# A change to a kernel

A Trainium2 kernel in Tile for eight cores. Each change is traced through the code before it is run; then its result is given, and at the end why.

## The inputs

From the reference program:

~~~python
D_MODEL = 1024
BATCH = 1
SEQ = 1024
DEPTH = 1
GDN_HEADS = 4
GDN_HEAD_DIM = 128
GDN_WIDTH = GDN_HEADS * GDN_HEAD_DIM
CONV_WIDTH = 4
CHUNK = 64
SWA_HEADS = 8
SWA_HEAD_DIM = 64
SWA_WIDTH = SWA_HEADS * SWA_HEAD_DIM
DILATED_PATTERNS = ((128, 1), (512, 4), (2048, 16))
NUM_BUCKETS = 32
MAX_DISTANCE = 2048
MIX_WIDTH = GDN_WIDTH + SWA_WIDTH
IN_SIZES = (GDN_WIDTH, GDN_WIDTH, GDN_WIDTH, GDN_WIDTH, GDN_HEADS, GDN_HEADS,
            SWA_WIDTH, SWA_WIDTH, SWA_WIDTH)
IN_COLS = sum(IN_SIZES)
D_FF = ((-(-8 * D_MODEL // 3)) + 255) // 256 * 256
RMS_EPS = 1e-6
kernel_name = 'hybrid_gdn_dilated_swa_block'
_drawn_inputs = setup_float32
def setup_float32(seed: int = 0) -> dict:
    key = jax.random.key(0)
    ks = jax.random.split(key, 16)
    f32 = jnp.float32
    nrm = lambda k_, shape, scale: jax.random.normal(k_, shape, f32) * scale
    dt = jnp.exp(jax.random.uniform(ks[4], (DEPTH, GDN_HEADS), f32, math.log(1e-3), math.log(1e-1)))
    return {
        'x': nrm(ks[0], (BATCH, SEQ, D_MODEL), 1.0),
        'w_in': nrm(ks[1], (DEPTH, D_MODEL, IN_COLS), D_MODEL ** -0.5),
        'conv_w': nrm(ks[2], (DEPTH, CONV_WIDTH, 3 * GDN_WIDTH), CONV_WIDTH ** -0.5),
        'a_log': jnp.log(jax.random.uniform(ks[3], (DEPTH, GDN_HEADS), f32, 1.0, 16.0)),
        'dt_bias': dt + jnp.log(-jnp.expm1(-dt)),
        'onorm_g': 1.0 + nrm(ks[5], (DEPTH, GDN_HEAD_DIM), 0.1),
        'rel_bias': nrm(ks[6], (NUM_BUCKETS, SWA_HEADS), 0.2),
        'w_out': nrm(ks[7], (DEPTH, MIX_WIDTH, D_MODEL), MIX_WIDTH ** -0.5),
        'g_mix_pre': 1.0 + nrm(ks[8], (DEPTH, D_MODEL), 0.1),
        'g_mix_post': 1.0 + nrm(ks[9], (DEPTH, D_MODEL), 0.1),
        'w_gate': nrm(ks[10], (DEPTH, D_MODEL, D_FF), D_MODEL ** -0.5),
        'w_up': nrm(ks[11], (DEPTH, D_MODEL, D_FF), D_MODEL ** -0.5),
        'w_down': nrm(ks[12], (DEPTH, D_FF, D_MODEL), D_FF ** -0.5),
        'g_ffn_pre': 1.0 + nrm(ks[13], (DEPTH, D_MODEL), 0.1),
        'g_ffn_post': 1.0 + nrm(ks[14], (DEPTH, D_MODEL), 0.1),
    }
def setup_float32(seed=0):
    import zlib
    import numpy as np
    out = dict(_drawn_inputs(seed))
    spreads = {}
    factors = {}
    for name, (base, spread) in spreads.items():
        noise = np.random.default_rng([zlib.crc32(name.encode()), seed]).standard_normal(out[name].shape)
        drawn = base * np.exp(spread * noise) if base else spread * noise
        out[name] = __import__('jax').numpy.asarray(drawn.astype(out[name].dtype))
    for name, factor in factors.items():
        out[name] = (out[name] * factor).astype(out[name].dtype)
    return out
def setup_inputs():
    return {k: jnp.asarray(v).astype(jnp.bfloat16) for k, v in setup_float32(0).items()}
~~~

## The kernel

This version passes the check below.

~~~python
from contextlib import ExitStack
import math
import ml_dtypes
import numpy as np
from concourse import bass, mybir
from concourse.libnrt import get_dma_mask_from_physical, logical_to_physical_core_id, PhysicalAddress
F32 = mybir.dt.float32
BF16 = mybir.dt.bfloat16
AF = mybir.ActivationFunctionType
ALU = mybir.AluOpType
AX = mybir.AxisListType
NEG = -1.0e30
GROUPS = [list(range(8))]
def input_shard_spec():
    return {}
def _bucket(dist):
    d = np.maximum(dist, 1).astype(np.float32)
    log_b = 16 + (np.log(d / np.float32(16)) / np.float32(math.log(2048 / 16)) * np.float32(16)).astype(np.int32)
    return np.where(dist < 16, dist, np.minimum(log_b, 31))
def _bias_onehot():
    oh = np.zeros((33, 2048), np.float32)
    def put(col, x, dil, step):
        ok = x >= 0 and x % step == 0 and x // step <= 128
        if ok:
            oh[int(_bucket(np.array([x // step * dil]))[0]), col] = 1.0
        else:
            oh[32, col] = NEG
    for y in range(383):
        put(y, y - 127, 1, 1)
        put(384 + y, 255 - y, 1, 1)
        put(768 + y, y - 127, 4, 1)
        put(1152 + y, 255 - y, 4, 1)
    for y in range(255):
        put(1536 + y, y - 127, 16, 2)
        put(1792 + y, 127 - y, 16, 2)
    return oh
def _consts():
    i = np.arange(128)
    parts = {}
    parts["ident"] = np.eye(128)
    parts["flip"] = np.eye(128)[::-1]
    same = (i[:, None] // 16) == (i[None, :] // 16)
    parts["m16"] = -1.0 * (same & (i[:, None] > i[None, :]))
    parts["m16t"] = -1.0 * (same & (i[:, None] < i[None, :]))
    for b in (16, 32, 64):
        blk = (i[:, None] // (2 * b)) == (i[None, :] // (2 * b))
        parts["mb%d" % b] = -1.0 * (blk & (i[:, None] % (2 * b) < b) & (i[None, :] % (2 * b) >= b))
    for r in range(4):
        parts["p2_%d" % r] = (i[None, :] == (4 * (i[:, None] % 32) + r)) * 1.0
    for r in range(8):
        parts["p3_%d" % r] = (i[None, :] == (8 * (i[:, None] % 16) + r)) * 1.0
    parts["lb2"] = (i[:, None] // 32 == np.arange(4)[None, :]) * 1.0
    parts["lb3"] = (i[:, None] // 16 == np.arange(8)[None, :]) * 1.0
    parts["U"] = (i[:, None] <= i[None, :]) * 1.0
    parts["cm"] = np.where(i[:, None] <= i[None, :], 0.0, NEG)
    order = ["ident", "U", "cm", "flip"]
    parts = {k: parts[k] for k in order + [k for k in parts if k not in order]}
    off, cols = {}, []
    at = 0
    for k, v in parts.items():
        off[k] = (at, v.shape[1])
        cols.append(v)
        at += v.shape[1]
    return off, np.concatenate(cols, 1).astype(ml_dtypes.bfloat16)
def kernel(tc, ins, outs):
    with ExitStack() as es:
        _kernel(tc, tc.nc, ins, outs, es)
def _kernel(tc, nc, ins, outs, es):
    out = outs[0]
    x, w_in, conv_w = ins["x"], ins["w_in"], ins["conv_w"]
    c_off, c_np = _consts()
    cd = nc.inline_tensor(c_np, name="cst_bf")
    ohd = nc.inline_tensor(_bias_onehot().astype(ml_dtypes.bfloat16), name="cst_oh")
    LNEXP = "natural_log_exp_and_others"
    mm = nc.tensor.matmul
    sb = es.enter_context(tc.tile_pool(name="sb", bufs=1))
    ps = es.enter_context(tc.tile_pool(name="ps", bufs=6, space=bass.MemoryType.PSUM))
    dr = es.enter_context(tc.tile_pool(name="dr", bufs=1, space=bass.MemoryType.DRAM))
    work_es = ExitStack()
    wk = work_es.enter_context(tc.tile_pool(name="wk", bufs=1))
    def psum(dt=F32, fill=False):
        if fill:
            return ps.tile([128, 512], dt, tag="pf", name="pf", bufs=2)
        return ps.tile([128, 512], dt, tag="ps", name="ps")
    def small(nm, w=8, dt=F32):
        return sb.tile([128, w], dt, name=nm)
    def tmp(nm, shape=(128, 4, 128), dt=BF16):
        return wk.tile(list(shape), dt, name=nm, tag="k1", bufs=10)
    kept_n = [0]
    def kept(nm, shape=(128, 8, 128), dt=BF16):
        kept_n[0] += 1
        return wk.tile(list(shape), dt, name=nm, tag="kp%d" % (kept_n[0] - 1))
    pid = nc.partition_id()
    head = pid % 4
    swa = pid // 4
    xt = [kept(f"xt{n}", (128, 1024)) for n in range(8)]
    kept_n[0] = 0
    cst = sb.tile([128, c_np.shape[1]], BF16, name="cst")
    C = lambda k: cst[:, c_off[k][0]:c_off[k][0] + c_off[k][1]]
    nc.scalar.dma_start(out=cst[:, 0:384], in_=cd[:, 0:384])
    for n in range(8):
        nc.sync.dma_start(out=xt[n][:], in_=x[0, n * 128:(n + 1) * 128, :])
    gpre = sb.tile([128, 8], BF16, name="gpre")
    nc.scalar.dma_start(out=gpre[:], in_=ins["g_mix_pre"][0, :].rearrange("(k p) -> p k", p=128))
    W = wk.tile([128, 8, 514], BF16, name="W", tag="W")
    wv = w_in[0, :, :].rearrange("(k p) c -> p k c", p=128)
    def wload(at, n, src):
        nc.sync.dma_start(out=W[:, :, at:at + n], in_=wv[:, :, bass.ds(src, n)])
    wload(0, 128, head * 128 + swa * 2056 + 512)
    rb = sb.tile([33, 2], BF16, name="rb")
    nc.vector.memset(rb[:], 1.0)
    nc.sync.dma_start(out=rb[0:32, :], in_=ins["rel_bias"][:, bass.ds(head * 2, 2)])
    wload(512, 1, head + 2048)
    wload(513, 1, head + 2052)
    wload(128, 128, head * 128 + swa * 2056)
    wload(256, 128, head * 128 + swa * 2056 + 1024)
    cw = sb.tile([128, 3, 4], BF16, name="cw")
    cv = conv_w[0, :, :].rearrange("j c -> c j")
    for s, o_ in enumerate((512, 0, 1024)):
        nc.sync.dma_start(out=cw[:, s, :], in_=cv[bass.ds(head * 128 + o_, 128), :])
    alog, dtb, ong = small("alog", 1, BF16), small("dtb", 1, BF16), small("ong", 1, BF16)
    nc.sync.dma_start(out=alog[:], in_=ins["a_log"][0, bass.ds(head, 1)].partition_broadcast(128))
    nc.sync.dma_start(out=dtb[:], in_=ins["dt_bias"][0, bass.ds(head, 1)].partition_broadcast(128))
    nc.sync.dma_start(out=ong[:], in_=ins["onorm_g"][0, :].unsqueeze(1))
    wload(384, 128, head * 128 + 1536)
    nc.sync.dma_start(out=cst[:, 384:], in_=cd[:, 384:])
    NF = 22
    wo = sb.tile([128, 8, 1024], BF16, name="wo")
    for r in range(8):
        nc.sync.dma_start(out=wo[:, r, :], in_=ins["w_out"][0, r * 128:(r + 1) * 128, :])
    ex = sb.tile([128, 2, 1024], BF16, name="ex")
    gffn = small("gffn", 8, BF16)
    nc.sync.dma_start(out=gffn[:], in_=ins["g_ffn_pre"][0, :].rearrange("(k p) -> p k", p=128))
    xr = ex[:, 0, :]
    nc.sync.dma_start(out=xr, in_=x[0, bass.ds(pid * 128, 128), :])
    gmix = ex[:, 1, :]
    nc.sync.dma_start(out=gmix, in_=ins["g_mix_post"][0, :].partition_broadcast(128))
    wg = sb.tile([128, 8, 2816], BF16, name="wg", tag="wg")
    wu = sb.tile([128, 8, 2816], BF16, name="wu")
    for k in range(8):
        nc.sync.dma_start(out=wg[:, k, :], in_=ins["w_gate"][0, k * 128:(k + 1) * 128, :])
        nc.sync.dma_start(out=wu[:, k, :], in_=ins["w_up"][0, k * 128:(k + 1) * 128, :])
    ident = C("ident")
    eps6, mhalf = small("eps6", 1), small("mhalf")
    nc.vector.memset(eps6[:], 1e-6)
    nc.vector.memset(mhalf[:], -0.5)
    ones_b = sb.tile([128, 128], BF16, name="ones_b")
    nc.vector.memset(ones_b[:], 1.0)
    def rsqrt_p(o, w):
        return nc.gpsimd.tensor_tensor(o, o, mhalf[:, 0:w], op=ALU.pow)
    def warm(n, rhs, fill=False):
        pt = psum(fill=fill)
        for _ in range(n):
            mm(pt[:, 0:rhs.shape[-1]], lhsT=ident, rhs=rhs, start=True, stop=True)
    warm(56, cst[:, 0:128])
    nc.scalar.preload_act_table_set(LNEXP)
    hT = wk.tile([128, 8, 1024], BF16, name="hT", tag="hT")
    ssx, gpre32 = small("ssx"), small("gpre32")
    pin = tc.keep_in_program_order
    dgr = []
    def square(n):
        jk = sb.tile([128, 1024], BF16, name="jk", tag="jk", bufs=2)
        rs = ssx[:, n:n + 1]
        if n % 2 == 0:
            pin(nc.scalar.activation(jk[:], xt[n][:], AF.Square, accum_out=rs))
        else:
            pin(nc.vector.scalar_tensor_tensor(jk[:], xt[n][:], 1.0, xt[n][:], op0=ALU.mult, op1=ALU.mult, accum_out=rs))
        pin(nc.gpsimd.tensor_scalar(rs, rs, 1.0 / 1024, 1e-6, op0=ALU.mult, op1=ALU.add))
        pin(rsqrt_p(rs, 1))
    def diag(n):
        d_ = sb.tile([128, 128], BF16, name="dr", tag="dr", bufs=8)
        pin(nc.vector.tensor_scalar(d_[:], ident, ssx[:, n:n + 1], None, op0=ALU.mult))
        dgr.append(d_)
    def transposes(hf):
        for k in range(8):
            pt = psum(fill=(k % 4 == 3))
            for q in range(4):
                mm(pt[:, q * 128:(q + 1) * 128], lhsT=xt[4 * hf + q][:, k * 128:(k + 1) * 128], rhs=dgr[4 * hf + q][:], start=True, stop=True)
            dst = hT[:, k, hf * 512:(hf + 1) * 512]
            if k % 2 == 0 or (hf == 0 and k == 7):
                nc.scalar.activation(dst, pt[:], AF.Copy, scale=gpre32[:, k:k + 1])
            else:
                nc.vector.tensor_scalar(dst, pt[:], gpre32[:, k:k + 1], None, op0=ALU.mult)
    pin(nc.vector.tensor_copy(gpre32[:], gpre[:]))
    for n in (0, 1):
        square(n)
    diag(0)
    for n in (2, 3):
        square(n)
    for n in (1, 2, 3):
        diag(n)
    for n in (4, 5):
        square(n)
    diag(4)
    for n in (6, 7):
        square(n)
    for n in (5, 6, 7):
        diag(n)
    transposes(0)
    transposes(1)
    pT = {}
    for s, nm in enumerate("kqv"):
        pT[nm] = wk.tile([128, 1027], BF16, name="pT" + nm)
        nc.gpsimd.memset(pT[nm][:, 0:3], 0.0)
    def proj(m, hf, fill=False):
        pt = psum(fill=fill)
        for k in range(8):
            mm(pt[:], lhsT=W[:, k, m * 128:(m + 1) * 128], rhs=hT[:, k, hf * 512:(hf + 1) * 512], start=(k == 0), stop=(k == 7))
        return pt
    def evac2(dst, pt, h):
        if h == 0:
            nc.scalar.copy(dst, pt)
        else:
            nc.vector.tensor_copy(dst, pt)
    ba = sb.tile([128, 8, 2], F32, name="ba")
    def proj_to(s, nm, fill=False, halves=(0, 1)):
        for hf in halves:
            pt = proj(s, hf, fill)
            evac2(pT[nm][:, 3 + hf * 512:515 + hf * 512], pt[:], hf)
    send = sb.tile([128, 8, 128], BF16, name="send")
    recv = sb.tile([128, 8, 128], BF16, name="recv")
    with tc.collective(replica_groups=GROUPS, shared_outs=[recv[:]], sems=1) as cc:
        with tc.If(pid < 4) as arm:
            kept_n[0] = 0
            cw32 = small("cw32", 12)
            nc.gpsimd.tensor_copy(cw32[:], cw[:].rearrange("p s j -> p (s j)"))
            dg = wk.tile([128, 12, 128], BF16, name="dg", tag="oh")
            for s in range(3):
                nc.gpsimd.tensor_tensor(dg[:, 4 * s:4 * s + 4, :], ident.unsqueeze(1).to_broadcast([128, 4, 128]),
                                        cw32[:, 4 * s:4 * s + 4].unsqueeze(2).to_broadcast([128, 4, 128]), op=ALU.mult)
            bap = psum()
            for hf in range(2):
                proj_to(0, "k", halves=(hf,))
                for n in range(4 * hf, 4 * hf + 4):
                    for k in range(8):
                        mm(bap[:, n * 2:n * 2 + 2], lhsT=hT[:, k, n * 128:(n + 1) * 128], rhs=W[:, k, 512:514],
                           start=(k == 0), stop=(k == 7))
            nc.vector.tensor_copy(ba[:], bap[:, 0:16].rearrange("p (n t) -> p n t", t=2))
            b_, a_ = ba[:, :, 0], ba[:, :, 1]
            e1, g = small("e1"), small("g")
            al32, dt32, nega, ong32 = small("al32", 1), small("dt32", 1), small("nega", 1), small("ong32", 1)
            nc.vector.tensor_copy(al32[:], alog[:])
            nc.vector.tensor_copy(dt32[:], dtb[:])
            nc.vector.tensor_copy(ong32[:], ong[:])
            z, az = small("z"), small("az")
            nc.vector.tensor_scalar(e1[:], b_, -40.0, None, op0=ALU.max)
            nc.vector.tensor_scalar(z[:], a_, dt32[:, 0:1], None, op0=ALU.add)
            nc.vector.tensor_scalar(az[:], z[:], -1.0, None, op0=ALU.mult)
            nc.vector.tensor_tensor(az[:], az[:], z[:], op=ALU.max)
            nc.scalar.activation(nega[:], al32[:], AF.Exp)
            nc.scalar.activation(az[:], az[:], AF.Exp, scale=-1.0)
            nc.scalar.activation(az[:], az[:], AF.Ln, bias=1.0)
            nc.scalar.activation(e1[:], e1[:], AF.Exp, scale=-1.0)
            nc.vector.tensor_scalar(nega[:], nega[:], -1.0, None, op0=ALU.mult)
            nc.vector.tensor_scalar(e1[:], e1[:], 1.0, None, op0=ALU.add)
            nc.vector.tensor_scalar(z[:], z[:], 0.0, None, op0=ALU.max)
            nc.vector.tensor_add(z[:], z[:], az[:])
            nc.vector.tensor_scalar(g[:], z[:], nega[:, 0:1], None, op0=ALU.mult)
            gh, gl = small("gh", 8, BF16), small("gl", 8, BF16)
            nc.vector.tensor_copy(gh[:], g[:])
            nc.vector.tensor_sub(gl[:], g[:], gh[:])
            U = C("U")
            pg = psum()
            mm(pg[:, 0:8], lhsT=U, rhs=gh[:], start=True, stop=False)
            mm(pg[:, 0:8], lhsT=U, rhs=gl[:], start=False, stop=True)
            mm(pg[:, 256:264], lhsT=ones_b[:], rhs=gh[:], start=True, stop=False)
            mm(pg[:, 256:264], lhsT=ones_b[:], rhs=gl[:], start=False, stop=True)
            gc, gt, ngc = small("gc"), small("gt"), small("ngc")
            nc.vector.tensor_scalar(ngc[:], pg[:, 0:8], -1.0, None, op0=ALU.mult)
            nc.vector.tensor_copy(gc[:], pg[:, 0:8])
            nc.vector.tensor_copy(gt[:], pg[:, 256:264])
            egc, ekd, ge = small("egc"), small("ekd"), small("ge")
            nc.vector.tensor_sub(ekd[:], gt[:], gc[:])
            nc.scalar.activation(egc[:], gc[:], AF.Exp)
            nc.scalar.activation(ekd[:], ekd[:], AF.Exp)
            nc.scalar.activation(ge[:], gt[:], AF.Exp)
            vsc = small("vsc")
            nc.gpsimd.tensor_tensor(vsc[:], e1[:], mhalf[:], op=ALU.pow)
            geI = kept("geI")
            nc.gpsimd.tensor_tensor(geI[:], ge[:].unsqueeze(2).to_broadcast([128, 8, 128]),
                                    ident.unsqueeze(1).to_broadcast([128, 8, 128]), op=ALU.mult)
            DT = kept("DT")
            last_exp = None
            for h in range(2):
                pt = psum()
                for n in range(4 * h, 4 * h + 4):
                    o = pt[:, (n % 4) * 128:(n % 4 + 1) * 128]
                    mm(o, lhsT=ident, rhs=C("cm"), start=True, stop=False)
                    mm(o, lhsT=gh[:, n:n + 1].to_broadcast([128, 128]), rhs=U, start=False, stop=False)
                    mm(o, lhsT=gl[:, n:n + 1].to_broadcast([128, 128]), rhs=U, start=False, stop=True)
                for n in range(4 * h, 4 * h + 4):
                    ai = nc.scalar.activation(DT[:, n, :], pt[:, (n % 4) * 128:(n % 4 + 1) * 128], AF.Exp, bias=ngc[:, n:n + 1])
                    tc.keep_in_program_order(ai)
            tok = {}
            def conv(s, nm, fill=False):
                tok[nm] = []
                for h in range(2):
                    pt = psum(fill=fill)
                    for n in range(4 * h, 4 * h + 4):
                        for j in range(4):
                            mm(pt[:, (n % 4) * 128:(n % 4 + 1) * 128], lhsT=pT[nm][:, n * 128 + j:n * 128 + j + 128],
                               rhs=dg[:, s * 4 + j, :], start=(j == 0), stop=(j == 3))
                    t = wk.tile([128, 4, 128], BF16, name="tok" + nm, tag="tok%s%d" % (nm, h))
                    ai = nc.scalar.activation(t[:].rearrange("p n c -> p (n c)"), pt[:], AF.Silu)
                    if s == 0 and h == 0:
                        tc.keep_in_program_order(ai)
                    tok[nm].append(t)
            ssk, ssq = small("ssk"), small("ssq")
            ksc, qsc, kgs, kds, qds = (small(n) for n in ("ksc", "qsc", "kgs", "kds", "qds"))
            kg, vt, kd, qd = kept("kg"), kept("vt"), kept("kd"), kept("qd")
            def scale_to(dst, src, sc, eng):
                for h in range(2):
                    if eng is nc.vector:
                        for q in range(4):
                            n = 4 * h + q
                            eng.tensor_scalar(dst(h)[:, q, :], src[h][:, q, :], sc[:, n:n + 1], None, op0=ALU.mult)
                    else:
                        tc.keep_in_program_order(eng.tensor_tensor(
                            dst(h), src[h][:], sc[:, 4 * h:4 * h + 4].unsqueeze(2).to_broadcast([128, 4, 128]), op=ALU.mult))
            def norm_scale(nm, ss, sc, mul_e1):
                ts = []
                for h in range(2):
                    cs = slice(4 * h, 4 * h + 4)
                    for q in range(4):
                        sq = sb.tile([128, 128], BF16, name="sq", tag="jk", bufs=2)
                        src, acc = tok[nm][h][:, q, :], ss[:, 4 * h + q:4 * h + q + 1]
                        if h == 1 and mul_e1:
                            nc.scalar.activation(sq[:], src, AF.Square, accum_out=acc)
                        else:
                            nc.vector.scalar_tensor_tensor(sq[:], src, 1.0, src, op0=ALU.mult, op1=ALU.mult, accum_out=acc)
                    if mul_e1:
                        nc.vector.scalar_tensor_tensor(sc[:, cs], ss[:, cs], 1e-6, e1[:, cs], op0=ALU.add, op1=ALU.mult)
                    else:
                        nc.vector.tensor_scalar(sc[:, cs], ss[:, cs], 1e-6, 128.0, op0=ALU.add, op1=ALU.mult)
                    tc.keep_in_program_order(rsqrt_p(sc[:, cs], 4))
                    if not mul_e1:
                        continue
                    t = wk.tile([128, 4, 128], BF16, name=nm + "t", tag="kt%d" % h)
                    for q in range(4):
                        nc.vector.tensor_scalar(t[:, q, :], tok[nm][h][:, q, :], sc[:, 4 * h + q:4 * h + q + 1], None, op0=ALU.mult)
                    ts.append(t)
                return ts
            conv(0, "k")
            kt = norm_scale("k", ssk, ksc, True)
            nc.vector.tensor_mul(kds[:], ksc[:], ekd[:])
            nc.vector.tensor_mul(kgs[:], ksc[:], egc[:])
            nc.vector.tensor_scalar(kgs[:], kgs[:], -1.0, None, op0=ALU.mult)
            fl = lambda ap: ap.rearrange("p n c -> p (n c)")
            def run(fn, dt=F32, fill=False):
                pts = []
                for h in range(2):
                    pt = psum(dt, fill)
                    for n in range(4 * h, 4 * h + 4):
                        fn(n, h, n % 4, pt[:, (n % 4) * 128:(n % 4 + 1) * 128])
                    pts.append(pt)
                return pts
            def take(nm, pts, dst=None, act=1):
                ts = []
                for h in range(2):
                    o = dst[:, 4 * h:4 * h + 4, :] if dst is not None else tmp(nm)[:]
                    evac2(fl(o), pts[h][:], 0 if h < act else 1)
                    ts.append(o)
                return ts
            def add_to(nm, pts, base, act0=False):
                ts = []
                for h in range(2):
                    o = tmp(nm)[:]
                    if h == 0 and act0:
                        nc.scalar.copy(fl(o), pts[h][:])
                    else:
                        nc.vector.tensor_tensor(fl(o), pts[h][:], fl(base[h]), op=ALU.add)
                    ts.append(o)
                return ts
            with tc.high_priority():
                kT = take("kT", run(lambda n, h, q, o: nc.tensor.transpose(o, kt[h][:, q, :], ident), BF16),
                          wk.tile([128, 8, 128], BF16, name="kT"))
                pk = run(lambda n, h, q, o: mm(o, lhsT=kT[h][:, q, :], rhs=kT[h][:, q, :], start=True, stop=True))
                ATt = wk.tile([128, 8, 128], BF16, name="AT", tag="kp8")
                AT = [ATt[:, 4 * h:4 * h + 4, :] for h in range(2)]
                for h in range(2):
                    nc.vector.tensor_mul(fl(AT[h]), pk[h][:], fl(DT[:, 4 * h:4 * h + 4, :]))
                pa = run(lambda n, h, q, o: nc.tensor.transpose(o, AT[h][:, q, :], ident), BF16)
                N, NT, XT = [], [], []
                BT = wk.tile([128, 3, 8, 128], BF16, name="BT", tag="BT")
                bc4 = lambda m: m.unsqueeze(1).to_broadcast([128, 4, 128])
                for h in range(2):
                    t = tmp("NT")
                    nc.vector.tensor_tensor(t[:], AT[h], bc4(C("m16t")), op=ALU.mult)
                    NT.append(t[:])
                    t = tmp("N")
                    nc.vector.tensor_tensor(t[:], pa[h][:].rearrange("p (n c) -> p n c", n=4), bc4(C("m16")), op=ALU.mult)
                    N.append(t[:])
                for h in range(2):
                    t = tmp("XT0")
                    nc.vector.tensor_tensor(t[:], NT[h], bc4(ident), op=ALU.add)
                    XT.append(t[:])
            proj_to(1, "q", True)
            conv(1, "q", True)
            norm_scale("q", ssq, qsc, False)
            for i, b in enumerate((16, 32, 64)):
                for h in range(2):
                    tc.keep_in_program_order(nc.gpsimd.tensor_tensor(
                        BT[:, i, 4 * h:4 * h + 4, :], AT[h], bc4(C("mb%d" % b)), op=ALU.mult))
            with tc.high_priority():
                P, PT = N, NT
                for lv in range(3):
                    P2 = take("P", run(lambda n, h, q, o: mm(o, lhsT=PT[h][:, q, :], rhs=P[h][:, q, :], start=True, stop=True)), act=2)
                    if lv < 2:
                        PT2 = take("PT", run(lambda n, h, q, o: mm(o, lhsT=P[h][:, q, :], rhs=PT[h][:, q, :], start=True, stop=True)))
                    else:
                        PT2 = None
                    P, PT = P2, PT2
                    XT = add_to("XT", run(lambda n, h, q, o: mm(o, lhsT=P[h][:, q, :], rhs=XT[h][:, q, :], start=True, stop=True)), XT)
                X = take("X", run(lambda n, h, q, o: nc.tensor.transpose(o, XT[h][:, q, :], ident), BF16))
                for i in range(3):
                    Y = take("Y", run(lambda n, h, q, o: mm(o, lhsT=BT[:, i, n, :], rhs=X[h][:, q, :], start=True, stop=True)), act=2)
                    def fm(n, h, q, o):
                        mm(o, lhsT=XT[h][:, q, :], rhs=Y[h][:, q, :], start=True, stop=(h == 1))
                        if h == 0:
                            mm(o, lhsT=ident, rhs=X[h][:, q, :], start=False, stop=True)
                    X2 = add_to("XM", run(fm), X, act0=True) if i < 2 else None
                    XT = add_to("XTM", run(lambda n, h, q, o: mm(o, lhsT=Y[h][:, q, :], rhs=XT[h][:, q, :], start=True, stop=True)), XT)
                    X = X2
            proj_to(2, "v", True)
            conv(2, "v", True)
            gateT = pT["k"]
            for hf in range(2):
                pt = proj(3, hf, True)
                tc.keep_in_program_order(nc.scalar.activation(gateT[:, hf * 512:(hf + 1) * 512], pt[:], AF.Silu))
            tc.keep_in_program_order(nc.vector.tensor_mul(qds[:], qsc[:], egc[:]))
            qt = []
            for h in range(2):
                t = wk.tile([128, 4, 128], BF16, name="qt", tag="kt%d" % h)
                for q in range(4):
                    nc.vector.tensor_scalar(t[:, q, :], tok["q"][h][:, q, :], qsc[:, 4 * h + q:4 * h + q + 1], None, op0=ALU.mult)
                qt.append(t)
            hs = lambda t: (lambda h: t[:, 4 * h:4 * h + 4, :])
            scale_to(hs(kg), tok["k"], kgs, nc.gpsimd)
            scale_to(hs(kd), tok["k"], kds, nc.gpsimd)
            scale_to(hs(vt), tok["v"], vsc, nc.gpsimd)
            scale_to(hs(qd), tok["q"], qds, nc.gpsimd)
            qT = take("qT", run(lambda n, h, q, o: nc.tensor.transpose(o, qt[h][:, q, :], ident), BF16, True),
                      kept("qT"))
            pq = run(lambda n, h, q, o: mm(o, lhsT=kT[h][:, q, :], rhs=qT[h][:, q, :], start=True, stop=True), fill=True)
            aT = kept("aT")
            for h in range(2):
                nc.vector.tensor_mul(fl(aT[:, 4 * h:4 * h + 4, :]), pq[h][:], fl(DT[:, 4 * h:4 * h + 4, :]))
            Wn, Uu = kept("Wn"), kept("Uu")
            take("", run(lambda n, h, q, o: mm(o, lhsT=XT[h][:, q, :], rhs=vt[:, n, :], start=True, stop=True)), Uu)
            take("", run(lambda n, h, q, o: mm(o, lhsT=XT[h][:, q, :], rhs=kg[:, n, :], start=True, stop=True)), Wn)
            def fmt_(n, h, q, o):
                mm(o, lhsT=ident, rhs=geI[:, n, :], start=True, stop=False)
                mm(o, lhsT=Wn[:, n, :], rhs=kd[:, n, :], start=False, stop=True)
            MT = wk.tile([128, 8, 128], BF16, name="MT", tag="kp1")
            take("", run(fmt_), MT)
            def fq(n, h, q, o):
                mm(o, lhsT=qd[:, n, :], rhs=ident, start=True, stop=False)
                mm(o, lhsT=Wn[:, n, :], rhs=aT[:, n, :], start=False, stop=True)
            Q2 = wk.tile([128, 8, 128], BF16, name="Q2", tag="BT")
            pts = run(fq)
            tc.keep_in_program_order(nc.scalar.copy(fl(Q2[:, 0:4, :]), pts[0][:]))
            tc.keep_in_program_order(nc.scalar.preload_act_table_set(LNEXP))
            nc.vector.tensor_copy(fl(Q2[:, 4:8, :]), pts[1][:])
            gog = [tmp("gog") for _ in range(2)]
            for h in range(2):
                nc.vector.tensor_scalar(fl(gog[h][:]), gateT[:, h * 512:(h + 1) * 512], ong32[:, 0:1], None, op0=ALU.mult)
            pc = [psum(), psum()]
            po = [psum(), psum(), psum()]
            po_at = lambda n: (po[0], n) if n < 4 else (po[n // 2 - 1], n % 2)
            S = wk.tile([128, 8, 128], BF16, name="S", tag="kp0")
            for h in range(2):
                for q in range(4):
                    n = 4 * h + q
                    if n < 7:
                        mm(pc[h][:, q * 128:(q + 1) * 128], lhsT=kd[:, n, :], rhs=Uu[:, n, :], start=(q == 0), stop=False, skip_group_check=True)
                    pt, at = po_at(n)
                    mm(pt[:, at * 128:(at + 1) * 128], lhsT=Uu[:, n, :], rhs=aT[:, n, :], start=(at == 0), stop=False, skip_group_check=True)
            pw = psum(fill=True)
            for n in range(8):
                h, q = n // 4, n % 4
                if n < 7:
                    o = pc[h][:, q * 128:(q + 1) * 128]
                    if n > 0:
                        mm(o, lhsT=MT[:, n, :], rhs=S[:, n, :], start=False, stop=False, skip_group_check=True)
                    nc.vector.tensor_copy(S[:, n + 1, :], o)
                if n > 0:
                    pt, at = po_at(n)
                    mm(pt[:, at * 128:(at + 1) * 128], lhsT=S[:, n, :], rhs=Q2[:, n, :], start=False, stop=False, skip_group_check=True)
                    if n < 7:
                        for _ in range(4):
                            mm(pw[:, 0:128], lhsT=ident, rhs=S[:, n, :], start=True, stop=True)
                if n in (3, 5, 7):
                    p0 = 0 if n < 5 else n - 5
                    w_ = 512 if n == 3 else 256
                    cl = slice(p0 * 128, p0 * 128 + w_)
                    pt = po_at(n)[0]
                    sqo = tmp("sqo", (128, 512))
                    nc.scalar.activation(sqo[:, cl], pt[:, 0:w_], AF.Square)
                    og = sb.tile([128, 512], F32, name="og", tag="jk", bufs=2)
                    nc.vector.tensor_mul(og[:, cl], pt[:, 0:w_], fl(gog[h][:])[:, cl])
                    pss = psum()
                    mm(pss[:, 0:w_], lhsT=ones_b[:], rhs=sqo[:, cl], start=True, stop=True)
                    for _ in range({3: 0, 5: 2, 7: 20}[n]):
                        mm(pw[:, 0:w_], lhsT=ident, rhs=sqo[:, cl], start=True, stop=True)
                    rsl = tmp("rsl", (128, 256), F32) if w_ == 256 else sb.tile([128, 512], F32, name="rsl", tag="jk", bufs=2)
                    nc.scalar.activation(rsl[:, 0:w_], pss[:, 0:w_], AF.Ln, scale=1.0 / 128, bias=eps6[:, 0:1])
                    nc.scalar.activation(rsl[:, 0:w_], rsl[:, 0:w_], AF.Exp, scale=-0.5)
                    nc.vector.tensor_mul(fl(send[:, 4 * h:4 * h + 4, :])[:, cl], og[:, cl], rsl[:, 0:w_])
        with arm.Else():
            kept_n[0] = 0
            flip = C("flip")
            vec_d = dr.tile([2, 2048 + 128], BF16, name="vec_d")
            oh = []
            for c in range(4):
                oh.append(tmp("oh", (33, 512)))
                nc.gpsimd.dma_start(out=oh[c][:], in_=ohd[:, c * 512:(c + 1) * 512])
            proj_to(0, "k")
            for c in range(4):
                pt = psum()
                mm(pt[0:2, :], lhsT=rb[:, :], rhs=oh[c][:], start=True, stop=True)
                vec = tmp("vec", (2, 512))
                nc.scalar.copy(vec[:], pt[0:2, :])
                nc.gpsimd.dma_start(out=vec_d[:, c * 512:(c + 1) * 512], in_=vec[:])
            proj_to(1, "q")
            hbt = wk.tile([128, 2, 1280], BF16, name="hbt", tag="BT")
            HB = [[], []]
            for hd in range(2):
                base = vec_d[hd:hd + 1, 0:2048]
                for (o, at, n_, w_) in ((0, 0, 4, 256), (1536, 1024, 2, 128)):
                    s_ap = bass.AP(tensor=base.tensor, offset=base.offset + o, ap=[[1, 128], [w_ + 128, n_], [1, w_]])
                    nc.scalar.dma_start(out=hbt[:, hd, at:at + n_ * w_].rearrange("p (n c) -> p n c", n=n_), in_=s_ap)
                    HB[hd] += [hbt[:, hd, at + i * w_:at + (i + 1) * w_] for i in range(n_)]
            negt = sb.tile([128, 128], BF16, name="negt")
            nc.gpsimd.memset(negt[:], NEG)
            def prep(hd):
                r0, r1 = hd * 64, hd * 64 + 64
                z0 = 64 - r0
                qTa, kTa = kept("qTa%d" % hd, (128, 1024)), kept("kTa%d" % hd, (128, 1024))
                nc.gpsimd.memset(kTa[z0:z0 + 64, :], 0.0)
                nc.gpsimd.memset(kTa[z0:z0 + 1, :], 1.0)
                nc.gpsimd.memset(qTa[z0:z0 + 64, :], 0.0)
                nc.vector.tensor_scalar(qTa[r0:r1, :], pT["q"][r0:r1, 3:1027], 0.125, None, op0=ALU.mult)
                nc.vector.tensor_copy(kTa[r0:r1, :], pT["k"][r0:r1, 3:1027])
                return qTa, kTa
            def prep_v(hd):
                r0, r1 = hd * 64, hd * 64 + 64
                VA = []
                vc, oc = (0, 64) if hd == 0 else (64, 0)
                for p_, st in enumerate((1, 4, 8)):
                    va = kept("va%d%d" % (hd, p_))
                    nc.gpsimd.memset(va[:, :, oc:oc + 64], 1.0)
                    pt = ps.tile([128, 1024], BF16, tag="ps", name="ps")
                    for blk in range(8):
                        if st == 1:
                            s_ = pT["v"][r0:r1, 3 + blk * 128:3 + (blk + 1) * 128]
                        elif st == 4:
                            r, n = blk // 2, blk % 2
                            s_ = pT["v"][r0:r1, 3 + 512 * n + r:3 + 512 * n + r + 509:4]
                        else:
                            s_ = pT["v"][r0:r1, 3 + blk:3 + blk + 1017:8]
                        nc.tensor.transpose(pt[:, blk * 64:(blk + 1) * 64], s_, ident[r0:r1, r0:r1])
                    nc.vector.tensor_copy(va[:, :, vc:vc + 64], pt[:, 0:512].rearrange("p (b c) -> p b c", b=8))
                    VA.append(va)
                return VA
            def pass1(hd, qTa, kTa):
                hbs = HB[hd]
                mr = 64 if hd == 0 else 0
                m1 = sb.tile([128, 8], BF16, name="m1", tag="m1", bufs=2)
                m2 = sb.tile([128, 4, 2], BF16, name="m2", tag="m2", bufs=2)
                m3 = sb.tile([128, 8], BF16, name="m3", tag="m3", bufs=2)
                for p_, (hb, mt, st) in enumerate(((hbs[1], m1, 1), (hbs[3], m2, 4))):
                    for qf in range(4):
                        pt = psum(fill=True)
                        for q in range(2):
                            blk = qf * 2 + q
                            o = pt[:, q * 256:(q + 1) * 256]
                            if st == 1:
                                n, r = blk, 0
                                qs = qTa[:, n * 128:(n + 1) * 128]
                                ks = lambda nn: kTa[:, nn * 128:(nn + 1) * 128]
                            else:
                                n, r = blk % 2, blk // 2
                                qs = qTa[:, 512 * n + r:512 * n + r + 509:4]
                                ks = lambda nn: kTa[:, 512 * nn + r:512 * nn + r + 509:4]
                            if n == 0:
                                mm(o[:, 0:128], lhsT=ident, rhs=negt[:], start=True, stop=True)
                                mm(o[:, 128:256], lhsT=flip, rhs=hb[:, 128:256], start=True, stop=False)
                                mm(o[:, 128:256], lhsT=qs, rhs=ks(0), start=False, stop=True)
                            else:
                                mm(o, lhsT=flip, rhs=hb, start=True, stop=False)
                                kk = kTa[:, (n - 1) * 128:(n + 1) * 128] if st == 1 else kTa[:, r:r + 1021:4]
                                mm(o, lhsT=qs, rhs=kk, start=False, stop=True)
                        m_ = mt[:] if st == 1 else mt[:].rearrange("p r n -> p (r n)")
                        nc.vector.tensor_reduce(m_[:, qf * 2:qf * 2 + 2], pt[:].rearrange("p (b c) -> p b c", b=2), axis=AX.X, op=ALU.max)
                for hf in range(2):
                    pt = psum(fill=True)
                    for q in range(4):
                        r = hf * 4 + q
                        o = pt[:, q * 128:(q + 1) * 128]
                        mm(o, lhsT=flip, rhs=hbs[5], start=True, stop=False)
                        mm(o, lhsT=qTa[:, r:r + 1017:8], rhs=kTa[:, r:r + 1017:8], start=False, stop=True)
                    nc.vector.tensor_reduce(m3[:, hf * 4:hf * 4 + 4], pt[:].rearrange("p (b c) -> p b c", b=4), axis=AX.X, op=ALU.max)
                m2x = sb.tile([128, 4, 2, 4], BF16, name="m2x", tag="m2x", bufs=2)
                nc.vector.tensor_tensor(m2x[:], m2[:].unsqueeze(3).to_broadcast([128, 4, 2, 4]),
                                        C("lb2").unsqueeze(1).unsqueeze(1).to_broadcast([128, 4, 2, 4]), op=ALU.mult)
                m3x = sb.tile([128, 8, 8], BF16, name="m3x", tag="m3x", bufs=2)
                nc.vector.tensor_tensor(m3x[:], m3[:].unsqueeze(2).to_broadcast([128, 8, 8]),
                                        C("lb3").unsqueeze(1).to_broadcast([128, 8, 8]), op=ALU.mult)
                pm = psum(fill=True)
                for r in range(4):
                    mm(pm[:, 0:8], lhsT=C("p2_%d" % r), rhs=m2x[:, r, :, :].rearrange("p n l -> p (n l)"), start=(r == 0), stop=(r == 3))
                for r in range(8):
                    mm(pm[:, 256:264], lhsT=C("p3_%d" % r), rhs=m3x[:, r, :], start=(r == 0), stop=(r == 7))
                mx = sb.tile([128, 8], BF16, name="mx", tag="mx", bufs=2)
                nc.vector.tensor_tensor(mx[:], m1[:], pm[:, 0:8], op=ALU.max)
                nc.vector.tensor_tensor(mx[:], mx[:], pm[:, 256:264], op=ALU.max)
                for hf in range(2):
                    pm = psum(fill=True)
                    for q in range(4):
                        n = hf * 4 + q
                        mm(pm[mr:mr + 1, q * 128:(q + 1) * 128], lhsT=mx[:, n:n + 1], rhs=ident, start=True, stop=True)
                    nc.vector.tensor_scalar(qTa[mr:mr + 1, hf * 512:(hf + 1) * 512], pm[mr:mr + 1, :], -1.0, None, op0=ALU.mult)
            def pass2(hd, qTa, kTa, VA):
                hbs = HB[hd]
                pn = [psum(), psum()]
                started = [False, False]
                def pv(lhsT, rhs, lo, sl):
                    bk = lo // 512
                    mm(pn[bk][:, sl], lhsT=lhsT, rhs=rhs, start=not started[bk], stop=False, skip_group_check=True)
                    started[bk] = True
                nr, dn = (slice(0, 64), slice(64, 128)) if hd == 0 else (slice(64, 128), slice(0, 64))
                fl = lambda ap: ap.rearrange("p n c -> p (n c)")
                rd = [None, None]
                def finish_ln(bk):
                    rd[bk] = sb.tile([128, 512], F32, name="rden", tag="jk", bufs=2)
                    tc.keep_in_program_order(nc.scalar.activation(rd[bk][nr, :], pn[bk][dn, :], AF.Ln))
                def finish(bk):
                    tc.keep_in_program_order(nc.scalar.activation(rd[bk][nr, :], rd[bk][nr, :], AF.Exp, scale=-1.0))
                    nc.vector.tensor_tensor(fl(send[nr, 4 * bk:4 * bk + 4, :]), pn[bk][nr, :], rd[bk][nr, :], op=ALU.mult)
                for hf in range(2):
                    pt = psum()
                    for q in range(4):
                        r = hf * 4 + q
                        o = pt[:, q * 128:(q + 1) * 128]
                        mm(o, lhsT=flip, rhs=hbs[4], start=True, stop=False)
                        mm(o, lhsT=kTa[:, r:r + 1017:8], rhs=qTa[:, r:r + 1017:8], start=False, stop=True)
                    pr = tmp("pr", (128, 512))
                    nc.scalar.activation(pr[:], pt[:], AF.Exp)
                    for q in range(4):
                        r = hf * 4 + q
                        pv(VA[2][:, r, :], pr[:, q * 128:q * 128 + 64], 0, slice(r, r + 505, 8))
                        pv(VA[2][:, r, :], pr[:, q * 128 + 64:q * 128 + 128], 512, slice(r, r + 505, 8))
                for r in range(4):
                    pt = psum()
                    o = pt[:, 0:256]
                    mm(o, lhsT=flip, rhs=hbs[2], start=True, stop=False)
                    mm(o, lhsT=kTa[:, r:r + 509:4], rhs=qTa[:, r:r + 1021:4], start=False, stop=True)
                    o = pt[:, 256:384]
                    mm(o, lhsT=flip, rhs=hbs[2][:, 0:128], start=True, stop=False)
                    mm(o, lhsT=kTa[:, 512 + r:512 + r + 509:4], rhs=qTa[:, 512 + r:512 + r + 509:4], start=False, stop=True)
                    pr = tmp("pr", (128, 512))
                    nc.scalar.activation(pr[:, 0:384], pt[:, 0:384], AF.Exp)
                    pv(VA[1][:, 2 * r, :], pr[:, 0:128], 0, slice(r, r + 509, 4))
                    pv(VA[1][:, 2 * r, :], pr[:, 128:256], 512, slice(r, r + 509, 4))
                    pv(VA[1][:, 2 * r + 1, :], pr[:, 256:384], 512, slice(r, r + 509, 4))
                for qf in range(4):
                    pt = psum()
                    for q in range(2):
                        kt_ = qf * 2 + q
                        wdt = 256 if kt_ < 7 else 128
                        o = pt[:, q * 256:q * 256 + wdt]
                        mm(o, lhsT=flip, rhs=hbs[0][:, 0:wdt], start=True, stop=False)
                        mm(o, lhsT=kTa[:, kt_ * 128:(kt_ + 1) * 128], rhs=qTa[:, kt_ * 128:kt_ * 128 + wdt], start=False, stop=True)
                    tot = 512 if qf < 3 else 384
                    pr = tmp("pr", (128, 512))
                    ai = nc.scalar.activation(pr[:, 0:tot], pt[:, 0:tot], AF.Exp)
                    if qf == 3:
                        tc.keep_in_program_order(ai)
                    for q in range(2):
                        kt_ = qf * 2 + q
                        for c in range(2 if kt_ < 7 else 1):
                            t0_ = (kt_ + c) * 128
                            pv(VA[0][:, kt_, :], pr[:, q * 256 + c * 128:q * 256 + (c + 1) * 128], t0_, slice(t0_ % 512, t0_ % 512 + 128))
                    if qf == 2:
                        finish_ln(0)
                finish(0)
                finish_ln(1)
                finish(1)
                if hd == 1:
                    warm(24, pr[:, 0:384], True)
            st_ = [prep(0), prep(1)]
            pass1(0, *st_[0])
            proj_to(2, "v")
            VA_ = [prep_v(0), prep_v(1)]
            pass1(1, *st_[1])
            pass2(0, *st_[0], VA_[0])
            pass2(1, *st_[1], VA_[1])
        inc = cc.remote_dma_broadcast_einops(recv[:], send[:], remote_sem=cc.sems[0], rearrange="R p S c -> S p R c")
        cc.wait_inc(cc.sems[0], inc, acquire=[recv[:]])
    work_es.close()
    bk_ = es.enter_context(tc.tile_pool(name="bk", bufs=1))
    hv = lambda t, hf: t[:, hf * 512:(hf + 1) * 512]
    wide = lambda nm, dt=F32, tag=None: bk_.tile([128, 1024], dt, name=nm, tag=tag or nm)
    gpost = wide("gpost", BF16)
    st2 = small("st2", 24)
    c = lambda n: st2[:, n:n + 1]
    g32 = small("g32")
    nc.vector.tensor_copy(g32[:], gffn[:])
    nc.scalar.copy(c(23), send[:, 7, 127:128])
    tc.keep_in_program_order(nc.scalar.preload_act_table(AF.Silu))
    wd = bk_.tile([128, NF, 1024], BF16, name="wd")
    nc.gpsimd.tensor_copy(gpost[:, 0:1], recv[:, 0, 0:1])
    nc.gpsimd.tensor_copy(wd[:, :, 0:1], recv[:, 0, 0:NF].unsqueeze(2))
    for f in range(NF):
        nc.sync.dma_start(out=wd[:, f, :], in_=ins["w_down"][0, f * 128:(f + 1) * 128, :])
    nc.sync.dma_start(out=gpost[:], in_=ins["g_ffn_post"][0, :].partition_broadcast(128))
    gath = sb.tile([128, 8, 1024], BF16, name="gath", tag="wg")
    u, x1b = wide("u"), wide("x1b", BF16)
    h2T = bk_.tile([128, 8, 128], BF16, name="h2T")
    parts = ((0, 512), (512, 256), (768, 256))
    pm = []
    for lo, n_ in parts:
        pt = psum()
        for r in range(8):
            mm(pt[:, 0:n_], lhsT=recv[:, r, :], rhs=wo[:, r, lo:lo + n_], start=(r == 0), stop=(r == 7))
        pm.append(pt)
    pin = tc.keep_in_program_order
    for i, (lo, n_) in enumerate(parts):
        cl, p_ = slice(lo, lo + n_), pm[i][:, 0:n_]
        jk = bk_.tile([128, 512], BF16, name="jka%d" % i)
        pin(nc.scalar.activation(jk[:, 0:n_], p_, AF.Square, scale=1.0 / 32, accum_out=c(i)))
        pin(nc.vector.tensor_tensor(u[:, cl], p_, gmix[:, cl], op=ALU.mult))
        if i == 0:
            warm(8, jk[:], True)
        if i == 1:
            nc.gpsimd.tensor_scalar(c(3), c(0), c(1), 1e-6, op0=ALU.add, op1=ALU.add)
    rs1, rs2, rs3, rsq = c(4), c(5), c(6), c(7)
    nc.gpsimd.tensor_tensor(rs1, c(3), c(2), op=ALU.add)
    rsqrt_p(rs1, 1)
    for lo, n_ in parts:
        cl = slice(lo, lo + n_)
        pin(nc.vector.scalar_tensor_tensor(x1b[:, cl], u[:, cl], rs1, xr[:, cl], op0=ALU.mult, op1=ALU.add))
    pts = [psum(), psum()]
    for k in range(8):
        mm(pts[k % 2][:, k // 2 * 128:(k // 2 + 1) * 128], lhsT=x1b[:, k * 128:(k + 1) * 128], rhs=ident, start=True, stop=True)
    for hf in range(2):
        jk = bk_.tile([128, 512], BF16, name="jkb", bufs=2)
        sq = lambda: pin(nc.scalar.activation(jk[:], hv(x1b, hf), AF.Square, scale=1.0 / 32, accum_out=c(8 + hf)))
        if hf == 0:
            sq()
    for k in range(8):
        src = pts[k % 2][:, k // 2 * 128:(k // 2 + 1) * 128]
        if k % 2 == 0:
            pin(nc.scalar.activation(h2T[:, k, :], src, AF.Copy, scale=g32[:, k:k + 1]))
        else:
            pin(nc.vector.tensor_scalar(h2T[:, k, :], src, g32[:, k:k + 1], None, op0=ALU.mult))
    sq()
    for hf in range(2):
        pin(nc.vector.scalar_tensor_tensor(hv(u, hf), hv(u, hf), rs1, hv(xr, hf), op0=ALU.mult, op1=ALU.add))
    nc.gpsimd.tensor_scalar(rs2, c(8), c(9), 1e-6, op0=ALU.add, op1=ALU.add)
    rsqrt_p(rs2, 1)
    nc.gpsimd.tensor_tensor(rsq, rs2, rs2, op=ALU.mult)
    d2 = bk_.tile([128, 2, 128], BF16, name="d2")
    d2f = bk_.tile([128, 128], F32, name="d2f")
    rb2 = bk_.tile([128, 128], F32, name="rb2")
    def bcast_rs2():
        pin(nc.vector.tensor_scalar(d2f[:], ident, rs2, None, op0=ALU.mult))
        pin(nc.vector.tensor_copy(d2[:, 0, :], d2f[:]))
        pin(nc.vector.tensor_sub(d2[:, 1, :], d2f[:], d2[:, 0, :]))
        pr2 = psum(fill=True)
        for i in range(2):
            pin(mm(pr2[:, 0:128], lhsT=ones_b[:], rhs=d2[:, i, :], start=(i == 0), stop=(i == 1)))
        pin(nc.vector.tensor_copy(rb2[:], pr2[:, 0:128]))
    act = bk_.tile([128, NF, 128], BF16, name="act")
    def up_gate(f2):
        pt = psum()
        for i, w_ in enumerate((wg, wg, wu, wu)):
            f = 2 * f2 + i % 2
            for k in range(8):
                ins_ = mm(pt[:, i * 128:(i + 1) * 128], lhsT=w_[:, k, f * 128:(f + 1) * 128], rhs=h2T[:, k, :], start=(k == 0), stop=(k == 7))
        if f2 == 1:
            pin(ins_)
        return pt
    def glu(f2, pt):
        sg = bk_.tile([128, 2, 128], F32, name="sg", bufs=3)
        nc.vector.tensor_tensor(sg[:], pt[:, 0:256].rearrange("p (f c) -> p f c", f=2), rb2[:].unsqueeze(1).to_broadcast([128, 2, 128]), op=ALU.mult)
        sl = bk_.tile([128, 256], BF16, name="sl", bufs=3)
        nc.scalar.activation(sl[:], sg[:].rearrange("p f c -> p (f c)"), AF.Silu)
        nc.vector.tensor_tensor(act[:, 2 * f2:2 * f2 + 2, :].rearrange("p f c -> p (f c)"), pt[:, 256:512], sl[:], op=ALU.mult)
    first = [up_gate(f2) for f2 in range(2)]
    bcast_rs2()
    for f2 in range(NF // 2):
        glu(f2, first[f2] if f2 < 2 else up_gate(f2))
    def phys(arm, rank):
        base = arm.logical - arm.logical % 8
        p = logical_to_physical_core_id(base + rank, arm.node_id_4)
        return p, PhysicalAddress.from_phys(p, node_id=arm.node_id_4), get_dma_mask_from_physical(arm.pa.phys, p)
    pd = []
    for lo, n_ in parts:
        pt = psum()
        for f in range(NF):
            mm(pt[:, 0:n_], lhsT=act[:, f, :], rhs=wd[:, f, lo:lo + n_], start=(f == 0), stop=(f == NF - 1))
        pd.append(pt)
    y = wide("y")
    fin = wide("fin", BF16)
    for i, (lo, n_) in enumerate(parts):
        cl, p_ = slice(lo, lo + n_), pd[i][:, 0:n_]
        jk = bk_.tile([128, 512], BF16, name="jkb", bufs=2)
        nc.scalar.activation(jk[:, 0:n_], p_, AF.Square, scale=1.0 / 32, accum_out=c(18 + i))
        nc.vector.scalar_tensor_tensor(y[:, cl], p_, rs2, gpost[:, cl], op0=ALU.mult, op1=ALU.mult)
        if i == 1:
            nc.gpsimd.tensor_tensor(c(18), c(18), c(19), op=ALU.add)
            nc.gpsimd.tensor_scalar(c(18), c(18), rsq, 1e-6, op0=ALU.mult, op1=ALU.add)
    nc.gpsimd.tensor_scalar(rs3, c(20), rsq, c(18), op0=ALU.mult, op1=ALU.add)
    rsqrt_p(rs3, 1)
    for lo, n_ in parts:
        cl = slice(lo, lo + n_)
        nc.vector.scalar_tensor_tensor(fin[:, cl], y[:, cl], rs3, u[:, cl], op0=ALU.mult, op1=ALU.add)
    halves = (slice(0, 512), slice(512, 1024))
    ranks = ((4, 8), (1, 4))
    with tc.collective(replica_groups=GROUPS, shared_outs=[gath[:]], sems=4) as cc:
        for arm in tc.SwitchCoreId([mybir.EngineType.Pool], n=128):
            me = arm.logical % 8
            if me:
                _, pa, mask = phys(arm, 0)
                for i, cl in enumerate(halves):
                    cc.remote_dma(gath[:, me, cl], fin[:, cl], remote_sem=cc.sems[(0 if me >= 4 else 2) + i],
                                  pid=pa.pnc, routing_id=pa.rid, dma_engine_mask=mask)
            else:
                cc.wait_entry_barrier(synchronizes=[])
                for g, (r0, r1) in enumerate(ranks):
                    tot = 0
                    for r in range(r0, r1):
                        p, _, _ = phys(arm, r)
                        tot += bin(get_dma_mask_from_physical(p, arm.pa.phys)).count("1")
                    for i, cl in enumerate(halves):
                        cc.wait_inc(cc.sems[2 * g + i], tot, acquire=[gath[:, r0:r1, cl]])
    nc.sync.dma_start(out=out[0, 0:128, :], in_=fin[:], cond=pid < 1)
    for g, (r0, r1) in enumerate(ranks):
        for cl in halves:
            q = nc.sync if g == 0 else nc.scalar
            q.dma_start(out=out[0, r0 * 128:r1 * 128, cl].rearrange("(r p) c -> p r c", p=128),
                        in_=gath[:, r0:r1, cl], cond=pid < 1)
~~~

## The check

Each version is built for the chip and then run in the instruction-level simulator with its race detector on. The run must end, and the outputs must be finite and agree with the reference within bounds. A version can fail by a data race, a semaphore race, a deadlock, NaN or inf, wrong values, a read of memory that it has not written, or a refusal by the build. The simulator fills memory that was never written with NaN and refuses most reads of bytes that still belong to an earlier tile. Tile gives a tile its slot at its first write; tiles of one tag take their slots in the order in which the code first writes them, while other ready work may be reordered; a deadlock over slots is found when the kernel is built.

## Change 1, to the kernel above

~~~diff
--- before.py
+++ after.py
@@ -487,8 +487,7 @@
                     pt, at = po_at(n)
                     mm(pt[:, at * 128:(at + 1) * 128], lhsT=S[:, n, :], rhs=Q2[:, n, :], start=False, stop=False, skip_group_check=True)
                     if n < 7:
-                        for _ in range(4):
-                            mm(pw[:, 0:128], lhsT=ident, rhs=S[:, n, :], start=True, stop=True)
+                        mm(pw[:], lhsT=S[:, n, :], rhs=fl(aT[:, 0:4, :]), start=True, stop=True)
                 if n in (3, 5, 7):
                     p0 = 0 if n < 5 else n - 5
                     w_ = 512 if n == 3 else 256
@@ -500,8 +499,8 @@
                     nc.vector.tensor_mul(og[:, cl], pt[:, 0:w_], fl(gog[h][:])[:, cl])
                     pss = psum()
                     mm(pss[:, 0:w_], lhsT=ones_b[:], rhs=sqo[:, cl], start=True, stop=True)
-                    for _ in range({3: 0, 5: 2, 7: 20}[n]):
-                        mm(pw[:, 0:w_], lhsT=ident, rhs=sqo[:, cl], start=True, stop=True)
+                    for _ in range({3: 0, 5: 1, 7: 11}[n]):
+                        mm(pw[:], lhsT=sqo[:, 256:384], rhs=fl(aT[:, 0:4, :]), start=True, stop=True)
                     rsl = tmp("rsl", (128, 256), F32) if w_ == 256 else sb.tile([128, 512], F32, name="rsl", tag="jk", bufs=2)
                     nc.scalar.activation(rsl[:, 0:w_], pss[:, 0:w_], AF.Ln, scale=1.0 / 128, bias=eps6[:, 0:1])
                     nc.scalar.activation(rsl[:, 0:w_], rsl[:, 0:w_], AF.Exp, scale=-0.5)
~~~

### Trace

1. Hunk one: for n in 1..6, four matmuls into `pw[:, 0:128]` (stationary `ident`, moving `S[:, n, :]`) become one into `pw[:]` with stationary `S[:, n, :]` and moving `fl(aT[:, 0:4, :])`. It touches the `pf` bank, `S` (tag kp0) and `aT`.
Hunk two: the filler counts go from {3: 0, 5: 2, 7: 20} to {3: 0, 5: 1, 7: 11}. Each filler becomes `mm(pw[:], lhsT=sqo[:, 256:384], rhs=fl(aT[:, 0:4, :]), ...)`, so it touches `pw`, `sqo` (tag k1, ten slots) and `aT`. No semaphore or tag is renamed.

2. Hunk one, shapes. `S[:, n, :]` is [128, 128] BF16, so K=128 and M=128. `fl(aT[:, 0:4, :])` merges n and c into 512 contiguous BF16 columns on 128 partitions. The output `pw[:]` is [128, 512] F32, 2048 bytes. The Trainium skill's PSUM page limits one matmul output to one bank of 512 fp32 columns, and this fills exactly one. Operands are both BF16 in SBUF; legal.

3. Hunk one, who writes the operands? `nc.vector.tensor_copy(S[:, n + 1, :], o)` at trip n=0 writes S[:, 1, :]; at n=1 the filler reads S[:, 1, :]. At n=3 it reads what trip 2 wrote. At n=6 it reads what trip 5 wrote. At n=7 the guard `if n < 7` skips it. The real matmul just before already reads the same `S[:, n, :]` as its stationary operand.

4. Is `aT` whole and still alive? `kept` counts from 0 in this arm: geI kp0, DT kp1, kg kp2, vt kp3, kd kp4, qd kp5, qT kp6, aT kp7, Wn kp8, Uu kp9. The explicit retags in this arm are kp8 (AT), kp1 (MT) and kp0 (S), none kp7. The loop `nc.vector.tensor_mul(fl(aT[:, 4 * h:4 * h + 4, :]), ...)` at h=0 writes aT[:, 0:4, :] completely, before `fq` and the output matmuls read it. The name `fl` in this arm is the lambda defined after the k scaling, so it is in scope.

5. Could `pw` suffer from a wider write? It comes from `psum(fill=True)`, one whole bank of its own, and nothing reads it afterwards. Every filler carries `start=True, stop=True`, and `pc` and `po` live in other banks, so no open group there loses its bits. Successive writers are all TensorE with full-height operands, in issue order.

6. Hunk two, trip n=3. p0=0, w_=512, `cl` = 0:512. `sqo` is a fresh `tmp("sqo", (128, 512))`, and the activation writes all 512 columns. The count is 0, so no filler runs.

7. Trip n=5. `p0 = 0 if n < 5 else n - 5` gives 0; `w_` is 256; `cl` = slice(0, 256). A new tile is made by `sqo = tmp("sqo", (128, 512))`. Its only write is `nc.scalar.activation(sqo[:, cl], pt[:, 0:w_], AF.Square)`, columns 0 to 255. The count is 1, so one filler reads `sqo[:, 256:384]`. Does anything write columns 256 to 383 of this tile? The `pss` matmul reads `sqo[:, cl]`; `og` and `rsl` are other tiles; no line writes there. The n=3 square that did fill 256:384 went into a different tile.

8. Could the slot make this harmless? Tag k1 has ten slots of 1024 bytes, recycled through NT, N, P, XT, Y and `gog`, many more than ten tiles. The upper half of the slot therefore holds bytes of an earlier tile, or nothing. Both are refused reads. That `pw` is never consumed does not matter, because the operand read itself is the fault. The removed form used `rhs=sqo[:, cl]` and stayed within the written columns.

9. Trip n=7. p0=2, w_=256, `cl` = 256:512. The fresh `sqo` is written in 256 to 511, so the eleven fillers reading 256:384 read written bytes. The fixed slice suits this trip only.

10. Waits removed: the old fillers' reads of `sqo` and `S` are replaced by reads of the same tiles, and dependencies are derived from those accesses, so no ordering another access needs is lost.

11. Weighing. Hunk one closes everywhere, and PSUM width is exact. The n=5 filler, executed once on each of the four cores with `pid < 4`, reads `sqo[:, 256:384]` of a tile written only in 0:256, on every schedule. No operand is illegal by shape or memory, so the build has no printed reason to refuse. The forecast is a refused read of another tile's or unwritten bytes at n=5.

Verdict before the run: it reads memory that it has not written, or goes out of bounds (chance of passing: 4 in 100).

### Result

The version read memory that it had not written, or went out of bounds.

~~~text
concourse.bass_interp.WorkerFailure: Worker process crashed during simulation: 1 (exit code 1), 2 (exit code 1), 3 (exit code 1), 4 (exit code 1)
Worker 1 raised RuntimeError: Attempt to read data for sbuf tensor sqo_1297 (id: 168) accessed memory that's potentially conflicting with
- XTM_972 (line 88, id: 141)
(The other workers' errors are in this exception's `raised`, and on stderr.)
~~~

## Trying a fix

Step 7 already found this fault: at n=5 the filler's `sqo[:, 256:384]` lies outside the written columns 0:256. The message names that tile, `sqo_1297` (id 168), and the earlier tile still owning bytes of its k1 slot, `XTM_972` (line 88, id 141).

~~~diff
--- before.py
+++ after.py
@@ -501,5 +501,5 @@
                     mm(pss[:, 0:w_], lhsT=ones_b[:], rhs=sqo[:, cl], start=True, stop=True)
                     for _ in range({3: 0, 5: 1, 7: 11}[n]):
-                        mm(pw[:], lhsT=sqo[:, 256:384], rhs=fl(aT[:, 0:4, :]), start=True, stop=True)
+                        mm(pw[:], lhsT=sqo[:, p0 * 128:p0 * 128 + 128], rhs=fl(aT[:, 0:4, :]), start=True, stop=True)
                     rsl = tmp("rsl", (128, 256), F32) if w_ == 256 else sb.tile([128, 512], F32, name="rsl", tag="jk", bufs=2)
                     nc.scalar.activation(rsl[:, 0:w_], pss[:, 0:w_], AF.Ln, scale=1.0 / 128, bias=eps6[:, 0:1])
~~~

At n=5 `p0` is 0, so the stationary operand is columns 0:128, inside the written 0:256. At n=7 `p0` is 2 and the slice stays 256:384, inside 256:512. Shapes, counts and tiles are unchanged. A second fault hidden by the first could sit in the n=7 fillers or hunk one, but `aT` and `S` are written and held in their own slots, and `pw` is never read. Chance of passing: 93 in 100.

The patched version passed the check.

The run confirms that keeping the filler's stationary slice inside the square's columns clears the refused read; the patched version was not run on a chip. It cures the fault, adds no wait that the `pss` matmul's read did not already need, and gives up nothing: the counts and the `aT` operand stay. A constant `sqo[:, 0:128]` would fail at n=7; squaring into all 512 columns would also serve only with more input than `pt[:, 0:w_]` holds.

## Why change 1 failed

The rule that decides is the check's own: most reads of bytes that still belong to an earlier tile are refused, this filler's operand read among them, whether or not the product is used. Before the change, `rhs=sqo[:, cl]` protected these lines, because the filler read the same `cl` that the square had just written on that trip.

On a chip the product goes only to `pw`, which no line reads, so stale operands could not alter an output: only the checker objects.

The trace in hindsight. Step 7 decided it, and step 8 gave the consequence. The result settles step 8's alternative, an earlier tile's bytes or nothing, in favour of the earlier tile. The patched version keeps hunk one and the `aT` moving operand, so steps 2 to 5 held in the simulator.

To carry over. When a read inside a loop swaps a slice that follows the trip for a fixed one, compare it on every trip with the columns that trip writes into its fresh tile, even if the result is discarded.
